# A change to a kernel

A Trainium2 kernel in Tile. Each change is traced through the code before it is run; then its result is given, and at the end why.

## The inputs

From the reference program:

~~~python
D_MODEL = 1024
BATCH = 1
SEQ = 1024
DEPTH = 1
DEC_BATCH = 1
DEC_SEQ = 256
PAST_LEN = 128
D_CONV = D_MODEL
CONV_WIDTH = 3
D_MLSTM = D_MODEL
N_MLSTM_HEADS = 4
HEAD_DIM = D_MLSTM // N_MLSTM_HEADS
CHUNK = 128
N_GATE_SLOTS = 4
D_IN = 4 * D_CONV + 5 * D_MLSTM + N_GATE_SLOTS * N_MLSTM_HEADS + 2 * D_MODEL
EPS = 1e-6
NEG_BIG = -1e30
kernel_name = "hybrid_conv_mlstm_bidir_encoder"
_drawn_inputs = setup_inputs
def setup_inputs(seed: int = 0) -> dict:
    key = jax.random.key(seed)
    ks = jax.random.split(key, 20)
    f32 = jnp.float32
    D = D_MODEL
    nrm = lambda k, shape, s: jax.random.normal(k, shape, f32) * s
    forget_base = 3.0 + jnp.linspace(0.0, 3.0, N_MLSTM_HEADS, dtype=f32)
    b_gates = jnp.stack([
        nrm(ks[0], (DEPTH, N_MLSTM_HEADS), 0.1),
        forget_base + nrm(ks[1], (DEPTH, N_MLSTM_HEADS), 0.1),
        nrm(ks[2], (DEPTH, N_MLSTM_HEADS), 0.1),
        forget_base + nrm(ks[3], (DEPTH, N_MLSTM_HEADS), 0.1),
    ], axis=1)
    return {
        "x_prompt": nrm(ks[4], (BATCH, SEQ, D), 1.0),
        "x_sample": nrm(ks[5], (DEC_BATCH, DEC_SEQ, D), 1.0),
        "c_prompt": nrm(ks[6], (BATCH, D), 1.0),
        "c_sample": nrm(ks[7], (DEC_BATCH, D), 1.0),
        "w_ada": nrm(ks[8], (DEPTH, D, 3 * D), 0.1 * D ** -0.5),
        "b_ada": nrm(ks[9], (DEPTH, 3 * D), 0.02),
        "norm_g": 1.0 + nrm(ks[10], (DEPTH, D), 0.02),
        "w_in": nrm(ks[11], (DEPTH, D, D_IN), D ** -0.5),
        "b_gates": b_gates,
        "conv_w": nrm(ks[12], (DEPTH, CONV_WIDTH, D_CONV), CONV_WIDTH ** -0.5),
        "conv_b": nrm(ks[13], (DEPTH, D_CONV), 0.02),
        "mh_norm_g": 1.0 + nrm(ks[14], (DEPTH, D_MLSTM), 0.02),
        "w_proj_conv": nrm(ks[15], (DEPTH, D_CONV, D), D_CONV ** -0.5),
        "w_proj_mlstm": nrm(ks[16], (DEPTH, D_MLSTM, D), D_MLSTM ** -0.5),
        "w_out": nrm(ks[17], (DEPTH, D, D), D ** -0.5),
        "final_norm_g": 1.0 + nrm(ks[18], (D,), 0.02),
    }
def setup_inputs(seed=0):
    import zlib
    import numpy as np
    out = dict(_drawn_inputs(seed))
    spreads = {}
    factors = {'b_ada': 6.929,
     'norm_g': 8.0,
     'b_gates': 4.101,
     'conv_b': 172.109,
     'mh_norm_g': 200.0,
     'w_proj_mlstm': 3.117,
     'final_norm_g': 22.149}
    for name, (base, spread) in spreads.items():
        noise = np.random.default_rng([zlib.crc32(name.encode()), seed]).standard_normal(out[name].shape)
        drawn = base * np.exp(spread * noise) if base else spread * noise
        out[name] = jnp.asarray(drawn.astype(out[name].dtype))
    for name, factor in factors.items():
        out[name] = (out[name] * factor).astype(out[name].dtype)
    return out
~~~

## The kernel

This version passes the check below. Parts that the changes do not touch are left out, as marked.

~~~python
from contextlib import ExitStack
from itertools import chain
import concourse.bass as bass
import concourse.tile as tile
from concourse import mybir
from concourse.masks import make_identity
from concourse._compat import with_exitstack
F32 = mybir.dt.float32
F32R = mybir.dt.float32r
AF = mybir.ActivationFunctionType
ALU = mybir.AluOpType
DRAM = bass.MemoryType.DRAM
PSUM = bass.MemoryType.PSUM
P = 128
# ... lines 15 to 17 left out
T = T0 + T1
NH = 4
HD = 256
NC = T // P
EPS = 1e-6
KSC = HD ** -0.5
# ... lines 24 to 28 left out
SEQS = [(0, 8), (8, 2)]
# ... lines 30 to 50 left out
    def buf(self, pool, shape, dt, tag, bufs, t=None):
        b = self.Buf(pool, shape, dt, tag, bufs, t)
        self.places.setdefault((id(pool), tag), []).append(b)
        return b
    def op(self, eng, us, f, r=(), w=(), after=(), low=False, slack=0.0):
        o = self.Op()
        o.eng, o.us, o.f, o.low, o.step, o.n, o.played, o.slack = eng, us, f, low, self.step, len(self.ops), False, slack
        o.before = set(after)
        for t in r:
            if t in self.writer:
                o.before.add(self.writer[t])
        for t in w:
            o.before.update(self.readers.get(t, ()))
            if t in self.writer:
                o.before.add(self.writer[t])
        for t in w:
            self.writer[t], self.readers[t] = o, []
        for t in r:
            if t not in w:
                self.readers.setdefault(t, []).append(o)
        o.before.discard(o)
        o.bufs = list(dict.fromkeys(b for t in (*r, *w) for b in (t if isinstance(t, tuple) else (t,)) if isinstance(b, self.Buf)))
        for b in o.bufs:
            b.users.append(o)
        self.ops.append(o)
        return o
# ... lines 77 to 79 left out
        after, count = {}, {}
# ... lines 81 to 161 left out
):
    nc = tc.nc
    V, A, G, PE = nc.vector, nc.scalar, nc.gpsimd, nc.tensor
# ... lines 165 to 174 left out
    const = ctx.enter_context(tc.tile_pool(name="const", bufs=1))
# ... lines 176 to 206 left out
    A.dma_start(rows[0:8, :], c_prompt.rearrange("a (r p) -> (a r) p", p=P))
    A.dma_start(rows[8:16, :], c_sample.rearrange("a (r p) -> (a r) p", p=P))
    A.dma_start(rows[RSH:RSH + 16, :], b_ada[0, 0:2 * D].rearrange("(r p) -> r p", p=P))
    A.dma_start(rows[RNG:RNG + 8, :], norm_g.rearrange("a (r p) -> (a r) p", p=P))
    A.dma_start(rows[RMH:RMH + 8, :], mh_norm_g.rearrange("a (r p) -> (a r) p", p=P))
    A.dma_start(rows[RCW:RCW + 24, :], conv_w.rearrange("a w (r p) -> (a w r) p", p=P))
    A.dma_start(rows[RCB:RCB + 8, :], conv_b.rearrange("a (r p) -> (a r) p", p=P))
# ... lines 214 to 222 left out
    gcol = const.tile([P, 4, 2, NH, NC], F32, name="gcol")
# ... lines 224 to 227 left out
    A.dma_start(b32[0:16, :], b_gates.rearrange("a s h -> (a s h)").rearrange("(x o) -> x o", o=1))
# ... lines 229 to 239 left out
    def split_w(pool, src, eng, shape=(P, 4, P)):
        wh = pool.tile(list(shape), F32R, tag="wh", name="wh")
        wl = pool.tile(list(shape), F32R, tag="wl", name="wl")
        A.copy(wh[:], src)
# ... lines 244 to 248 left out
    op, buf = board.op, board.buf
    hand = ctx.enter_context(ExitStack())
    hand.enter_context(tc.manual_schedule(engines={e.engine for e in (V, A, G, PE, nc.sync)}))
# ... lines 252 to 270 left out
    def split_op(src, r, shape=(P, 4, P)):
        wh, wl = (buf(wp, list(shape), F32R, nm, 4) for nm in ("wh", "wl"))
        op("ACT", .63, lambda: A.copy(wh[:], src()), r=r, w=[wh])
# ... lines 274 to 307 left out
    def both_parts(nm, src, ks=range(4)):
        for i in ks:
# ... lines 310 to 312 left out
            op("ACT", .73, lambda hi=hi, x=x: A.copy(hi(), x[:]), r=[(x, 0), (x, 1)], w=[bh])
# ... lines 314 to 319 left out
    def beginning():
# ... lines 321 to 331 left out
        def norm_x(cs):
            n, s = len(cs), slice(cs[0], cs[-1] + 1)
            sq = [("ssq", c) for c in cs]
            for c in cs:
                on_dve = c % 2 and c < 8
                (out, jt), (x, tok) = junks[on_dve], x_at[c]
                if on_dve:
                    op("DVE", 1.3, lambda c=c, x=x, out=out: V.tensor_tensor_reduce(
                        out=out(), in0=x(), in1=x(), op0=ALU.mult,
                        op1=ALU.add, scale=1.0, scalar=0.0, accum_out=ssq[:, c:c + 1]), r=[tok], w=[jt, ("ssq", c)])
                else:
                    op("ACT", 1.35, lambda c=c, x=x, out=out: A.activation(
                        out(), x(), AF.Square, bias=zero[:, 0:1], scale=1.0,
# ... lines 345 to 347 left out
            r, t = (const.tile([P, n], F32, name=f"{nm}{cs[0]}") for nm in ("rr", "rt"))
            op("ACT", .3, lambda: A.activation(r[:], ssq[:, s], AF.Sqrt, bias=zero[:, 0:1], scale=1.0), r=sq, w=[("rr", cs[0])])
# ... lines 350 to 355 left out
            op("DVE", 1.0, newton, r=[*sq, ("rr", cs[0])], w=[("rst", cs[0])])
            for c in cs:
                x, tok = x_at[c]
                op("DVE", .75, lambda c=c, x=x: V.tensor_scalar(out=x(), in0=x(), scalar1=rst[:, c:c + 1], scalar2=None,
                                                                op0=ALU.mult), r=[tok, ("rst", cs[0])], w=[tok])
        def turn_x(cs, kts):
            t0, tn = cs[0] * P, len(cs) * P
            l, smp = t0 // TH2, int(cs[0] > 7)
            for kt in kts:
                px = misc_buf()
                dst, d0 = xt[kt // 4, l][kt % 4], t0 % TH2
                def turn(px=px, kt=kt):
                    for j, c in enumerate(cs):
                        PE.transpose(px[:, j * P:(j + 1) * P], x_at[c][0]()[:, kt * P:(kt + 1) * P], ident[:])
                op("PE", .14 * len(cs), turn, r=[x_at[c][1] for c in cs], w=[px])
                sc, sh, tok = s1[:, kt, smp:smp + 1], shf[:, kt, smp:smp + 1], ("s1", kt // 4)
                if kt % 2 == (cs[0] in (3, 8)):
                    op("ACT", .37 + .1 * len(cs), lambda px=px, dst=dst, d0=d0, sc=sc, sh=sh: A.activation(
                        dst[:, d0:d0 + tn], px[:, :tn], AF.Identity, bias=sh, scale=sc), r=[px, tok], w=[(dst, int(d0 > 0))])
                else:
                    op("DVE", .39 + .1 * len(cs), lambda px=px, dst=dst, d0=d0, sc=sc, sh=sh: V.tensor_scalar(
# ... lines 377 to 379 left out
        op("ACT", 1.3, lambda: A.activation(ssq[:, 0:1], zero[:], AF.Sqrt, bias=zero[:, 0:1], scale=1.0), w=[("ssq", 0)])
# ... lines 381 to 392 left out
        def adaln(i):
# ... lines 394 to 406 left out
            for j in range(2):
                m, f = buf(cp, [P, 4, P], F32, "comb", 5), (V.tensor_copy, A.copy)[j]
# ... lines 409 to 432 left out
        for kt in lows:
            board.step = kt - 10
            for cs in GROUPS[:2]:
                turn_x(cs, [kt])
# ... lines 437 to 440 left out
        for kt in lows:
            board.step = kt - 2
            for cs in GROUPS[2:]:
                turn_x(cs, [kt])
        board.step = 2
        combine(B12, B12, B11)
        for kt in lows:
            board.step = -4 + kt
            for cs in GROUPS[:2]:
                turn_x(cs, [kt + 4])
            both_parts("b21", B21, [kt])
        for k in range(2, 12):
# ... lines 453 to 455 left out
            if k == 2:
                board.step = -6
                for kt in highs:
                    board.step = -6 + kt // 2 - 2
                    for cs in GROUPS[2:]:
                        turn_x(cs, [kt])
# ... lines 462 to 485 left out
    def tanh_half(out, in_):
        A.activation(out, in_, AF.Tanh, bias=zero[:, 0:1], scale=0.5)
# ... lines 488 to 502 left out
    class Strassen:
# ... lines 504 to 567 left out
        def e_11(self, acc):
# ... lines 569 to 571 left out
            op("ACT", .69, lambda: A.copy(two(p1()), acc[:, :, 0:TQ]), r=[acc], w=[p1.tok])
# ... lines 573 to 610 left out
    def go(k):
# ... lines 612 to 617 left out
        def mm(k_):
            wh, wl = w
            mh, ml = (MOV[mv][part][k_]() for part in range(2))
            for n, (st_, m_) in enumerate(((wh, mh), (wh, ml), (wl, mh))):
                for q in range(2):
                    PE.matmul(acc[:, q, 0:TQ], st_[:, k_, :], m_[:, q * TQ:(q + 1) * TQ],
                              start=k_ == 0 and n == 0, stop=k_ == 3 and n == 2)
        for k_ in range(4):
            op("PE", .84, lambda k_=k_: mm(k_), r=[*w, *((MOV_B[mv][part][k_]) for part in range(2))] + ([acc] if k_ else []),
# ... lines 627 to 644 left out
        to = {}
# ... lines 646 to 663 left out
    def conv_pairs(j):
        to = {}
# ... lines 666 to 699 left out
        def mul_cv(sl, last=False):
            def f(t):
                cv = Slice(to["cv"], sl)
                mul(cv, t)
                if last:
                    H = new_q()
                    op("ACT", .73, lambda: A.copy(H().bitcast(F32R), cv()), r=[cv.tok], w=[H.tok])
# ... lines 707 to 715 left out
    def by_tokens(dst, t, r0, l):
        vt = new_q()
        op("DVE", .85, lambda: V.transpose(vt(), t()), r=[t.tok], w=[vt.tok])
        for a in range(4):
            cs = slice(r0 + 32 * a, r0 + 32 * a + 32)
            store(80, dst[l * TH2:(l + 1) * TH2, cs].rearrange("(b i) j -> i b j", i=32),
                  lambda a=a: vt()[32 * a:32 * a + 32].rearrange("p (b j) -> p b j", j=32), [vt.tok])
    def head_pair(col, dst, h):
        def result(b, l):
            r0 = h * HD + b * P
# ... lines 726 to 731 left out
        return Strassen(col + h * HD, col + h * HD + P, result(0, 0), result(1, 0), result(0, 1), result(1, 1))
    def head_pairs(hs):
        return [head_pair(col, dst, h) for h in hs for col, dst in ((CK, kT_dr), (CV, None), (CQ, qT_dr))]
    pre_f, pre_i = (gcol[:, k].rearrange("p d h c -> p d (h c)") for k in range(2))
    def gate_inputs():
# ... lines 737 to 747 left out
        def gate_product(*terms):
            acc = buf(psX, [P, 2, 512], F32, "acc", 3)
            for i, (k0, mv) in enumerate(terms):
                def mm(i=i, k0=k0, mv=mv):
                    for k in range(4):
                        for n in range(2):
                            m = MOV[mv][n][k]()
                            for q in range(2):
                                PE.matmul(acc[0:32, q, 0:TQ], gw()[:, k0 + k, :], m[:, q * TQ:(q + 1) * TQ],
                                          start=i + k + n == 0, stop=i == len(terms) - 1 and k == 3 and n == 1)
                op("PE", 2.35, mm, r=[w, *MOV_B[mv][0], *MOV_B[mv][1]] + ([acc] if i else []), w=[acc], slack=2.0)
# ... lines 759 to 763 left out
        op("ACT", .69, lambda: A.activation(two(gb()[0:32, :]), head(first), AF.Identity, bias=b32[:, 0:1], scale=1.0),
# ... lines 765 to 784 left out
    def recurrences():
# ... lines 786 to 825 left out
        then("ACT", .4)(lambda: A.activation(e[:], e[:], AF.Exp, bias=zero[:, 0:1], scale=1.0))
# ... lines 827 to 887 left out
        def _():
            for (c0, n) in SEQS:
                for dst, src in ((d0, bl), (d1, sm)):
                    V.tensor_copy(hc(dst, 0)[:, :, c0 + 1:c0 + n], hc(src, 0)[:, :, c0:c0 + n - 1])
                    V.tensor_copy(hc(dst, 1)[:, :, c0:c0 + n - 1], hc(src, 1)[:, :, c0 + 1:c0 + n])
# ... lines 893 to 903 left out
        def kind(k):
            return gcol[:, k].rearrange("p d h c -> p d (h c)")
# ... lines 906 to 917 left out
        def _():
            for t, sc in ((kind(1), 1.0), (kind(2), -1.0), (kind(3), 1.0), (dv, 1.0)):
                A.activation(t, t, AF.Exp, bias=zero[:, 0:1], scale=sc)
# ... lines 921 to 948 left out
    def weights(i):
        gx = gcol[:, 0].rearrange("p d h c -> p d (h c)")
# ... lines 951 to 955 left out
        for d in range(2):
            for j in range(2):
                op("ACT", .39, lambda d=d, j=j: A.activation(abc()[:, d, j, :], abc()[:, d, j, :], AF.Exp,
                                                             bias=gx[:, d, 2 * i + j:2 * i + j + 1], scale=1.0),
# ... lines 960 to 993 left out
        advance(ends[n + 1])
    advance(ends[9])
    def first_y():
        res = []
        for n in range(2):
            res.append([buf(hp, [P, 4, TH2], F32R, ("b00", "b10")[n] + part, 1) for part in "HL"])
            for t, src in zip(res[-1], yc_dr):
                t.open = True
                for k in (0, 2):
                    load(640, lambda t=t, k=k: fp(t[:, k:k + 2]),
                         src[:].rearrange("(k p) t -> p k t", p=P)[:, 4 * n + k:4 * n + k + 2, 0:TH2], (), [(t, k)])
        return res
    third = {}
    for k in range(at[0], len(todo)):
        n, m = divmod(k - at[0], 7)
        board.step = k
        if n < KT and m == 0:
            third[n] = thirds(n)
        if n < KT and m == 6:
            third[n]()
        go(k)
    board.step = len(todo) - 4
    y_c = first_y()
    raws_c = [raw_tile() for _ in range(2)]
    for j, raw in enumerate(raws_c):
        load(512, lambda raw=raw: raw[:], wpc[:, 4 * j:4 * j + 4, 0:2 * P], (), [raw])
    board.step = len(todo) - 2
    ws_c = [[split_op(lambda raw=raw, m=m: raw[:, :, m * P:(m + 1) * P], [raw]) for raw in raws_c] for m in range(2)]
    for ws in ws_c:
        for w in ws:
            for b in w:
                b.open = True
    board.KB_US, board.FIRST = 385.0, 5.0
    board.play()
    board.KB_US, board.FIRST = Board.KB_US, Board.FIRST
    rstack.close()
    sstack.close()
    xstack.close()
    hstack.close()
    pstack.close()
    bstack = ctx.enter_context(ExitStack())
    psB = bstack.enter_context(tc.tile_pool(name="psB", bufs=3, space=PSUM))
    psM = bstack.enter_context(tc.tile_pool(name="psM", bufs=1, space=PSUM))
    thp = ctx.enter_context(tc.tile_pool(name="thp", bufs=3, side="right"))
    yq = ctx.enter_context(tc.tile_pool(name="yq", bufs=1))
    mstack = ctx.enter_context(ExitStack())
    qkv = mstack.enter_context(tc.tile_pool(name="qkv", bufs=1))
    def resident(shape, nm, n):
        res = []
        for pool, tag in ((yq, f"y{n}"), (qkv, f"o{n}")):
            res.append(buf(pool, shape, F32, tag, 1, pool.tile(shape, F32, tag=tag, name=nm)))
        return res
    qTs, kTs = resident([P, 2, T], "qT", 0), resident([P, 2, T], "kT", 1)
    vNs, kept = resident([P, NC, HD + 2], "vN", 2), resident([P, NC - 2, HD + 2], "kept", 3)
    ssqms, rstms = ([qkv.tile([P, NC], F32, name=f"{nm}{i}") for i in range(2)] for nm in ("ssqm", "rstm"))
    for i in range(2):
        G.memset(vNs[i][:, :, HD:HD + 1], 1.0)
        G.memset(vNs[i][:, :, HD + 1:HD + 2], 0.0)
    mp_ = mstack.enter_context(tc.tile_pool(name="ml", bufs=2))
    def slot(d, c):
        return c - (c > 7) if d else c - 1 - (c > 8)
    PIECES = ((0, 5), (5, 8), (8, 10))
    def piece(c):
        return 0 if c < 5 else 1 if c < 8 else 2
    def load_head(h, n, which="qkv"):
        i, (c0, c1) = h % 2, PIECES[n]
        hs, ts_ = slice(h * HD, (h + 1) * HD), slice(c0 * P, c1 * P)
        kb = 128 * (c1 - c0)
        if "v" in which:
            load(kb, lambda: vNs[i][:, c0:c1, 0:HD], v_dr[ts_, hs].rearrange("(c p) d -> p c d", p=P), (), [(vNs[i], n)], h > 0)
        for nm, t, src in (("q", qTs[i], qT_dr), ("k", kTs[i], kT_dr)):
            if nm in which:
                load(kb, lambda t=t: t[:, :, ts_], src[hs, ts_].rearrange("(b p) t -> p b t", p=P), (), [(t, n)], h > 0)
    class Sweep:
        def __init__(self, h, d, p):
            self.h, self.d, self.i, self.p, self.C = h, d, h % 2, p, None
            self.order, self.first, self.has_state, self.has_query = [], set(), set(), set()
            for c0, n in SEQS[::1 - 2 * d]:
                cs = list(range(c0, c0 + n))[::1 - 2 * d]
                self.order += cs
# ... lines 1074 to 1079 stand in the diff
            i, C = self.i, self.C
            pq = buf(psM, [P, 512], F32, "qc", 1)
# ... lines 1082 to 1093 stand in the diff
            op("ACT", .51, lambda: A.activation(wv[:], vNs[i][:, c, :], AF.Copy, bias=0.0,
                                                scale=gcol[:, 3, self.d, h, c:c + 1]), r=[(vNs[i], n)], w=[wv])
            pu = buf(psM, [P, 2, 512], F32, "u", 1)
            def mm():
                for db in range(2):
                    PE.matmul(pu[:, db, 0:HD + 2], k[:, db * P:(db + 1) * P], wv[:], start=True, stop=True)
            op("PE", .88, mm, r=[k, wv], w=[pu])
            C0 = self.C
            C1 = self.C = buf(mp_, [P, 2, HD + 2], F32, f"C{self.p}", 2)
            if c in self.first:
                op("DVE", .7, lambda: V.tensor_copy(C1[:], pu[:, :, 0:HD + 2]), r=[pu], w=[C1])
            else:
                op("DVE", .76, lambda: V.scalar_tensor_tensor(
                    out=C1[:], in0=C0[:], scalar=decay[:, self.d, h, c:c + 1], in1=pu[:, :, 0:HD + 2],
                    op0=ALU.mult, op1=ALU.add), r=[pu, C0], w=[C1])
    class Pairs:
        def __init__(self, h, g, d):
            self.h, self.i, self.g, self.d = h, h % 2, g, d
            self.abc = buf(mp_, [P, 2, 2, P], F32, "abc", 3)
            self.qcf = buf(mp_, [P, 2, HD + 2], F32, "qcf", 3)
            self.den, self.r = (buf(mp_, [P, 2, 2], F32, nm, 3) for nm in ("den", "r"))
            self.og = buf(mp_, [P, 2, 2 * P], F32, "og", 3)
            load(256, lambda: self.abc[:].rearrange("p d j s -> p (d j s)"), ex_dr[(h * NC + g) // 2], (),
                 [(self.abc, 0), (self.abc, 1)])
            load(256, lambda: self.og[:], og_dr[h * HD:(h + 1) * HD, g * P:(g + 2) * P].rearrange("(b p) t -> p b t", p=P),
                 (), [(self.og, 0), (self.og, 1)])
        def inter(self, c):
            return lambda: self.qcf[:, c - self.g, :], (self.qcf, c - self.g)
        @staticmethod
        def alone(d, c):
            c0, n = SEQS[c >= 8]
            return c == (c0 + n - 1 if d else c0)
        def scores(self, c):
            i, j, h, g = self.i, c - self.g, self.h, self.g
            abc, den, r, qcf = self.abc, self.den, self.r, self.qcf
            tsl = slice(c * P, (c + 1) * P)
            pS = buf(psB, [P, 512], F32, "misc", 3)
            def mm():
                for kd in range(2):
                    PE.matmul(pS[:, 0:P], qTs[i][:, kd, tsl], kTs[i][:, kd, tsl], start=kd == 0, stop=kd == 1)
            op("PE", .45, mm, r=[(qTs[i], piece(c)), (kTs[i], piece(c))], w=[pS])
            def weigh(d):
                inter = 0.0
                if not self.alone(d, c):
                    inter = qcf[:, j, HD:HD + 1] if d == self.d else kept[i][:, slot(d, c), HD:HD + 1]
                V.tensor_tensor_reduce(out=abc[:, d, j, :], in0=pS[:, 0:P], in1=abc[:, d, j, :], op0=ALU.mult,
                                       op1=ALU.add, scale=KSC, scalar=inter, accum_out=den[:, j, d:d + 1])
            for d in (1 - self.d, self.d):
                tok = [] if self.alone(d, c) else [(qcf, j) if d == self.d else (kept[i], c)]
                op("DVE", .43, lambda d=d: weigh(d), r=[pS, (abc, j)] + tok, w=[(den, j, d), (abc, j)])
        def factors(self):
            den, r, h, g = self.den, self.r, self.h, self.g
            def f():
                V.scalar_tensor_tensor(out=r[:], in0=den[:], scalar=-1.0,
                                       in1=gcol[:, 2, :, h, g:g + 2].rearrange("p d j -> p j d"),
                                       op0=ALU.mult, op1=ALU.max)
                V.tensor_tensor(out=r[:], in0=r[:], in1=den[:], op=ALU.max)
                V.reciprocal(r[:], r[:])
            op("DVE", .6, f, r=[(den, j, d) for j in range(2) for d in range(2)], w=[r])
        def values(self, c):
            i, j = self.i, c - self.g
            abc, r, qcf = self.abc, self.r, self.qcf
            Pt, Ps = (buf(mp_, [P, P], F32, nm, 2) for nm in ("Pt", "Ps"))
            op("ACT", .39, lambda: A.activation(Pt[:], abc[:, 0, j, :], AF.Copy, bias=0.0, scale=r[:, j, 0:1]),
               r=[r, (abc, j)], w=[Pt])
            op("DVE", .46, lambda: V.scalar_tensor_tensor(out=Pt[:], in0=abc[:, 1, j, :], scalar=r[:, j, 1:2], in1=Pt[:],
                                                          op0=ALU.mult, op1=ALU.add), r=[r, (abc, j), Pt], w=[Pt])
            pT = buf(psB, [P, 512], F32, "misc", 3)
            op("PE", .15, lambda: PE.transpose(pT[:, 0:P], Pt[:], ident[:]), r=[Pt], w=[pT])
            op("ACT", .27, lambda: A.copy(Ps[:], pT[:, 0:P]), r=[pT], w=[Ps])
            pv = buf(psB, [P, 512], F32, "misc", 3)
            op("PE", .5, lambda: PE.matmul(pv[:, :HD], Ps[:], vNs[i][:, c, :HD], start=True, stop=True),
               r=[Ps, (vNs[i], piece(c))], w=[pv])
            d, dk = self.d, 1 - self.d
            fresh = not self.alone(d, c)
            def one():
                V.scalar_tensor_tensor(out=qcf[:, j, :HD], in0=qcf[:, j, :HD], scalar=r[:, j, d:d + 1], in1=pv[:, :HD],
                                       op0=ALU.mult, op1=ALU.add)
            def two_():
                V.scalar_tensor_tensor(out=qcf[:, j, :HD], in0=kept[i][:, slot(dk, c), :HD], scalar=r[:, j, dk:dk + 1],
                                       in1=qcf[:, j, :HD] if fresh else pv[:, :HD], op0=ALU.mult, op1=ALU.add)
# ... lines 1175 to 1178 left out
            junk = buf(mp_, [P, HD], F32, "junk", 1)
            op("ACT", .7, lambda: A.activation(junk[:], qcf[:, j, :HD], AF.Square, bias=zero[:, 0:1], scale=1.0,
                                               accum_out=ssqms[i][:, c:c + 1]), r=[(qcf, j)], w=[junk, ("ssq", i, c)])
        def finish(self):
# ... lines 1183 to 1185 left out
            r, t = (buf(mp_, [P, 2], F32, nm, 2) for nm in ("rs_r", "rs_t"))
            op("DVE", .18, lambda: V.tensor_scalar(out=sv, in0=sv, scalar1=1.0 / HD, scalar2=EPS, op0=ALU.mult, op1=ALU.add),
               r=sq, w=sq)
            op("ACT", .3, lambda: A.activation(r[:], sv, AF.Sqrt, bias=zero[:, 0:1], scale=1.0), r=sq, w=[r])
# ... lines 1190 to 1196 left out
            for j in range(2):
                hm = (lambda j=j: qcf[:, j, :HD])
                op("ACT", .46, lambda hm=hm, j=j: A.activation(hm(), hm(), AF.Copy, bias=0.0, scale=rv[:, j:j + 1]),
                   r=[(qcf, j), ("rstm", i, g)], w=[(qcf, j)])
            for db in range(2):
# ... lines 1202 to 1209 left out
                r0 = h * HD + db * P
# ... lines 1211 to 1229 left out
    class Filler:
# ... lines 1231 to 1235 left out
                b.open = False
        def load_w(self, m):
            m4 = m % 4
            raws = self.raws[m] = [buf(wp, [P, 4, 2 * P], F32, "raw", 3) for _ in range(2)]
            for j, raw in enumerate(raws):
                load(512, lambda raw=raw: raw[:], wpc[:, 4 * j:4 * j + 4, 2 * m4 * P:(2 * m4 + 2) * P], (), [raw])
        def split(self, i):
            self.ws[i] = []
            for raw in self.raws[i // 2]:
                wh, wl = (buf(wp, [P, 4, P], F32R, nm, 4) for nm in ("wh", "wl"))
                src = (lambda raw=raw: raw[:, :, i % 2 * P:(i % 2 + 1) * P])
                op("ACT", .63, lambda wh=wh, src=src: A.copy(wh[:], src()), r=[raw], w=[wh])
                op("POOL", 1.36, lambda wh=wh, wl=wl, src=src: G.tensor_tensor(out=wl[:], in0=src(), in1=fp(wh[:]),
                                                                               op=ALU.subtract), r=[raw, wh], w=[wl])
                self.ws[i].append((wh, wl))
        def load_y(self, b):
            t0 = HBS[b][0]
            self.y[b] = []
            for n in range(2):
                self.y[b].append([buf(hp, [P, 4, TH2], F32R, ("b00", "b10")[n] + part, 1) for part in "HL"])
                for t, src in zip(self.y[b][-1], yc_dr):
                    for k in (0, 2):
                        load(640, lambda t=t, k=k: fp(t[:, k:k + 2]),
                             src[:].rearrange("(k p) t -> p k t", p=P)[:, 4 * n + k:4 * n + k + 2, t0:t0 + TH2], (), [(t, k)], True)
        def unit(self, after):
            u = self.at
            if u == len(self.units):
                return
            self.at += 1
            b, n, q = self.units[u]
            i = u // 2
            if q == 0:
                if 0 < i < 2 * KT - 1:
                    self.split(i + 1)
                if i % 2 == 0 and i < 2 * KT - 2:
                    self.load_w(i // 2 + 1)
                if i == KT:
                    self.load_y(1)
                t0 = HBS[b][0]
                self.th[i] = buf(thp, [P, TH2], F32, "th", 3)
                load(320, lambda i=i: self.th[i][:], th_dr[n * P:(n + 1) * P, t0:t0 + TH2], (), [(self.th[i], 0), (self.th[i], 1)])
            acc = buf(psM, [P, 512], F32, "acc", 2)
            y, ws, th = self.y[b], self.ws[i], self.th[i]
            qs = slice(q * TQ, (q + 1) * TQ)
            def mm(part):
                for kt in range(2 * part, 2 * part + 2):
                    wh, wl = (w[:, kt % 4, :] for w in ws[kt // 4])
                    yH, yL = (t[:, kt % 4, qs] for t in y[kt // 4])
                    PE.matmul(acc[:, :TQ], wh, yH, start=kt == 0, stop=False)
                    PE.matmul(acc[:, :TQ], wh, yL, start=False, stop=False)
                    PE.matmul(acc[:, :TQ], wl, yH, start=False, stop=kt == KT - 1)
            for part in range(4):
                ops = [*ws[part // 2], *((t, part % 2 * 2) for t in y[part // 2])]
                op("PE", .88, lambda part=part: mm(part), r=ops + ([acc] if part else []), w=[acc], low=u >= 18,
                   after=after if part == 0 else ())
            op("DVE", .48, lambda: times_1p(th[:, qs], th[:, qs], acc[:, :TQ]), r=[acc, (th, q)], w=[(th, q)])
            if q == 1:
                t0 = HBS[b][0]
                op("SP", 320, lambda: dma(zc_dr[n * P:(n + 1) * P, t0:t0 + TH2], th[:]), r=[(th, 0), (th, 1)], w=[("zc", n, b)])
    def first_ym(n):
        y = [buf(yq, [P, 4, TH2], F32R, f"y{2 * n + part}", 1) for part in range(2)]
        v = ym_dr[:].rearrange("(k p) t -> p k t", p=P)
        for k in range(4):
            raw = buf(thp, [P, TH2], F32, "th", 3)
            kt = 4 * n + k
            load(320, lambda raw=raw, kt=kt: raw[:], v[:, kt, TH2:T], [("ym", kt // 2, g, kt % 2) for g in (4, 6, 8)], [raw])
            op("ACT", .8, lambda raw=raw, k=k: A.copy(y[0][:, k], raw[:]), r=[raw], w=[(y[0], k)])
            op("DVE", .9, lambda raw=raw, k=k: V.tensor_tensor(out=y[1][:, k], in0=raw[:], in1=fp(y[0][:, k]),
                                                               op=ALU.subtract), r=[raw, (y[0], k)], w=[(y[1], k)])
        return y
    fills = Filler()
    PACE = [min(4 + s, 12) if s < 10 else 12 + (s - 9) * 4 // 7 if s < 17 else 16 if s < 21 else min(17 + (s - 21) * 13 // 28, 30) if s < 50 else 32
            for s in range(10 * NH + 15)]
    one, two_ = ([Sweep(h, (h < 2) ^ p, p) for h in range(NH)] for p in range(2))
    prs = {}
    def second(s):
        h, i = divmod(s - 10, 10)
        return (h, two_[h].order[i], i) if 0 <= h < NH else (None, None, None)
    DOWN, UP = (2, 1, 0), (0, 1, 2)
    for s in range(10 * NH + 15):
# ... lines 1316 to 1322 stand in the diff
        h, i = divmod(s, 10)
        mark = len(board.ops)
        if h < NH:
            c, d = one[h].order[i], one[h].d
            one[h].query(c, lambda h=h, c=c, d=d: kept[h % 2][:, slot(d, c), :], (kept[h % 2], c))
# ... lines 1328 to 1335 stand in the diff
        if h is not None:
            g = c - c % 2
            if i % 2 == 0:
                prs[h, g] = Pairs(h, g, two_[h].d)
            two_[h].query(c, *prs[h, g].inter(c))
            two_[h].state(c)
            prs[h, g].scores(c)
            if i % 2:
                prs[h, g].factors()
        h, c, i = second(s - 2)
        if h is not None:
            prs[h, c - c % 2].values(c)
        h, c, i = second(s - 4)
# ... lines 1349 to 1355 stand in the diff
            fills.unit(after)
        if s == 45:
            ym0 = [first_ym(0)]
    ym0.append(first_ym(1))
    board.play()
    ym0 = [[[b.t for b in y] for y in ym0]]
    hand.close()
    mstack.close()
    bstack.close()
    yr = ctx.enter_context(tc.tile_pool(name="yr", bufs=1, side="right"))
    def load_y(src, t0):
        v = src[:].rearrange("(k p) t -> p k t", p=P)
        res = []
        for n in range(2):
            yH, yL = (yq.tile([P, 4, TH2], F32R, tag=f"y{2 * n + part}", name="y") for part in range(2))
            for k in range(0, 4, 2):
                raw = yr.tile([P, 2, TH2], F32, tag="yraw", name="yraw")
                dma(raw[:], v[:, 4 * n + k:4 * n + k + 2, t0:t0 + TH2])
                A.copy(yH[:, k:k + 2], raw[:])
                V.tensor_tensor(out=yL[:, k:k + 2], in0=raw[:], in1=fp(yH[:, k:k + 2]), op=ALU.subtract)
            res.append((yH, yL))
        return res
    psD = ctx.enter_context(tc.tile_pool(name="psD", bufs=8, space=PSUM))
    wo_p = ctx.enter_context(tc.tile_pool(name="wo", bufs=2))
    ep = ctx.enter_context(tc.tile_pool(name="ep", bufs=2))
    mgp = ctx.enter_context(tc.tile_pool(name="mgp", bufs=1))
    gbc = [mgp.tile([P, D], F32, name=f"gbc{s}") for s in range(2)]
    fng = mgp.tile([P, D], F32, name="fng")
    def acc_d():
        return psD.tile([P, 512], F32, tag="acc", name="accd")
    def merge(t0, y, mH, mL):
        for n, q, acc in proj_y(wpm, y, acc_d):
            if q == 0:
                th = thp.tile([P, TH2], F32, tag="th", bufs=3, name="th")
                zc = ep.tile([P, TH2], F32, tag="zc", name="zc")
                dma(th[:], th_dr[D + n * P:D + (n + 1) * P, t0:t0 + TH2])
                dma(zc[:], zc_dr[n * P:(n + 1) * P, t0:t0 + TH2])
            qs = slice(q * TQ, (q + 1) * TQ)
            times_1p(th[:, qs], th[:, qs], acc[:, :TQ])
            V.tensor_tensor(out=th[:, qs], in0=th[:, qs], in1=zc[:, qs], op=ALU.add)
            mh, ml = (m[n // 4][:, n % 4, qs] for m in (mH, mL))
            A.copy(mh, th[:, qs])
            V.tensor_tensor(out=ml, in0=th[:, qs], in1=fp(mh), op=ALU.subtract)
    def finish(c0, last, mH, mL):
        n5 = range(TH2 // P)
        ob = mgp.tile([P, 5, D], F32, tag="ob", name="ob")
        ssq = ep.tile([P, 5, 2], F32, tag="ssq", name="ssq")
        ms = ep.tile([P, 5], F32, tag="ms", name="ms")
        for j in n5:
            dma(ob[:, j, :], x_rows(c0 + j))
        def product_o(pd, half, ws, j):
            ts_ = slice(j * P, (j + 1) * P)
            for k in range(4):
                kt = 4 * half + k
                sH, sL = mH[half][:, k, ts_], mL[half][:, k, ts_]
                PE.matmul(pd, sH, ws[0][:, k, :], start=kt == 0, stop=False)
                PE.matmul(pd, sH, ws[1][:, k, :], start=False, stop=False)
                PE.matmul(pd, sL, ws[0][:, k, :], start=False, stop=kt == KT - 1)
        def residual(pd, j, n2):
            ns = slice(n2 * 512, (n2 + 1) * 512)
            t = ep.tile([P, 4 * P], F32, tag="t", name="t")
            V.tensor_tensor(out=t[:], in0=pd, in1=gbc[0 if c0 + j < 8 else 1][:, ns], op=ALU.mult)
            V.tensor_tensor(out=ob[:, j, ns], in0=ob[:, j, ns], in1=t[:], op=ALU.add)
            A.activation(t[:], ob[:, j, ns], AF.Square, bias=zero[:, 0:1], scale=1.0,
                         accum_out=ssq[:, j, n2:n2 + 1])
            G.tensor_tensor(out=ob[:, j, ns], in0=ob[:, j, ns], in1=fng[:, ns], op=ALU.mult)
        def part_sums():
            V.tensor_scalar(out=ms[:], in0=ssq[:, :, 0], scalar1=1.0 / D, scalar2=EPS, op0=ALU.mult, op1=ALU.add)
        def norm_out(j0, j1):
            n, js = j1 - j0, slice(j0, j1)
            v, r, t = ms[:, js], *(ep.tile([P, n], F32, tag=f"n{i}", name=f"n{i}")[:] for i in range(2))
            V.scalar_tensor_tensor(out=v, in0=ssq[:, js, 1], scalar=1.0 / D, in1=v, op0=ALU.mult, op1=ALU.add)
            A.activation(r, v, AF.Sqrt, bias=zero[:, 0:1], scale=1.0)
            V.reciprocal(r, r)
            if n == 1:
                V.scalar_tensor_tensor(out=t, in0=r, scalar=r, in1=v, op0=ALU.mult, op1=ALU.mult)
            else:
                V.tensor_tensor(out=t, in0=r, in1=r, op=ALU.mult)
                V.tensor_tensor(out=t, in0=t, in1=v, op=ALU.mult)
            V.tensor_scalar(out=t, in0=t, scalar1=-0.5, scalar2=1.5, op0=ALU.mult, op1=ALU.add)
            V.tensor_tensor(out=r, in0=t, in1=r, op=ALU.mult)
            for j in range(j0, j1):
                rj = r[:, j - j0:j - j0 + 1]
                if last and j == 4:
                    hs = slice(0, D // 2), slice(D // 2, D)
                    V.tensor_scalar(out=ob[:, j, hs[0]], in0=ob[:, j, hs[0]], scalar1=rj, scalar2=None, op0=ALU.mult)
                    A.activation(ob[:, j, hs[1]], ob[:, j, hs[1]], AF.Copy, bias=0.0, scale=rj)
                    for cs in hs:
                        dma(y_rows(c0 + j)[:, cs], ob[:, j, cs])
                else:
                    V.tensor_scalar(out=ob[:, j, :], in0=ob[:, j, :], scalar1=rj, scalar2=None, op0=ALU.mult)
                    dma(y_rows(c0 + j), ob[:, j, :])
        def weights_o(n2, half):
            wh, wl = (wo_p.tile([P, 4, 4 * P], F32R, tag=nm, name=nm) for nm in ("wh", "wl"))
            for m in range(2):
# ... lines 1451 to 1453 left out
                A.copy(wh[:, :, ms_], raw[:])
# ... lines 1455 to 1510 left out
~~~

## The check

Each version is built for the chip and then run in the instruction-level simulator with its race detector on. The run must end, and the outputs must be finite and agree with the reference within bounds. A version can fail by a data race, a semaphore race, a deadlock, NaN or inf, wrong values, a read of memory that it has not written, or a refusal by the build. The simulator fills memory that was never written with NaN and refuses most reads of bytes that still belong to an earlier tile. Tile gives a tile its slot at its first write; tiles of one tag take their slots in the order in which the code first writes them, while other ready work may be reordered; a deadlock over slots is found when the kernel is built.

## Change 1, to the kernel above

~~~diff
--- before.py
+++ after.py
@@ -1074,6 +1074,8 @@
                 self.has_state.update(cs[:-1])
                 self.has_query.update(cs[1:])
                 self.first.add(cs[0])
+                if n == 2:
+                    self.short = cs
         def query(self, c, dst, tok):
             if c not in self.has_query:
                 return
@@ -1082,12 +1084,30 @@
             def mm():
                 for kd in range(2):
                     PE.matmul(pq[:, 0:HD + 2], qTs[i][:, kd, c * P:(c + 1) * P], C[:, kd, :], start=kd == 0, stop=kd == 1)
-            op("PE", .88, mm, r=[(qTs[i], piece(c)), C], w=[pq])
+            if c == self.short[1]:
+                w, c0 = self.w, self.short[0]
+                op("PE", .46, lambda: PE.matmul(pq[:, 0:HD + 2], w[:, 0:P], vNs[i][:, c0, :], start=True, stop=True),
+                   r=[w, (vNs[i], piece(c0))], w=[pq])
+            else:
+                op("PE", .88, mm, r=[(qTs[i], piece(c)), C], w=[pq])
             op("ACT", .47, lambda: A.activation(dst(), pq[:, 0:HD + 2], AF.Copy, bias=0.0,
                                                 scale=gcol[:, 1, self.d, self.h, c:c + 1]), r=[pq], w=[tok])
+        def crossed(self, c):
+            i, t = self.i, self.short[1]
+            pu, self.w = buf(psM, [P, 2, 512], F32, "u", 1), buf(mp_, [P, HD + 2], F32, "wv", 4)
+            w = self.w
+            def mm():
+                for kd in range(2):
+                    PE.matmul(pu[:, 0, 0:P], kTs[i][:, kd, c * P:(c + 1) * P], qTs[i][:, kd, t * P:(t + 1) * P],
+                              start=kd == 0, stop=kd == 1)
+            op("PE", .45, mm, r=[(kTs[i], piece(c)), (qTs[i], piece(t))], w=[pu])
+            op("ACT", .29, lambda: A.activation(w[:, 0:P], pu[:, 0, 0:P], AF.Copy, bias=0.0,
+                                                scale=gcol[:, 3, self.d, self.h, c:c + 1]), r=[pu], w=[w])
         def state(self, c):
             if c not in self.has_state:
                 return
+            if c == self.short[0]:
+                return self.crossed(c)
             i, n, h = self.i, piece(c), self.h
             k, wv = buf(mp_, [P, HD], F32, "k", 6), buf(mp_, [P, HD + 2], F32, "wv", 4)
             load(128, lambda: k[:], kn_dr[c * P:(c + 1) * P, h * HD:(h + 1) * HD], (), [k])
@@ -1316,7 +1336,7 @@
         board.step = s
         if s == 0:
             fills.unit(())
-            load_head(0, 2, "v")
+            load_head(0, 2)
         h, c, i = second(s - 3)
         if h is not None and h + 2 < NH and c in (5, 7, 9):
             load_head(h + 2, (5, 7, 9).index(c))
@@ -1328,8 +1348,8 @@
             one[h].state(c)
         if s == 0:
             fills.unit(())
-            for n in DOWN:
-                load_head(0, n, "q" if n == 2 else "qv")
+            for n in DOWN[1:]:
+                load_head(0, n, "qv")
             fills.unit(())
             fills.unit(())
         h, c, i = second(s)
@@ -1349,7 +1369,7 @@
         if h is not None and i % 2 == 0:
             prs[h, c - c % 2].finish()
         if s in (3, 5):
-            for h, n in ((0, 0), (1, 2), (1, 1)) if s == 3 else ((1, 0), (0, 1), (0, 2)):
+            for h, n in ((0, 0), (1, 2), (1, 1)) if s == 3 else ((1, 0), (0, 1)):
                 load_head(h, n, "qkv" if h else "k")
         after = [o for o in board.ops[mark:] if o.eng == "PE"][:1]
         while fills.at < PACE[s]:
~~~

### Trace

1. Diff in order.
 - `Sweep.__init__`: stores `self.short = cs` for the two-chunk sequence (chunks 8, 9).
 - `query`: for the second short chunk, one matmul of `self.w` against `vNs` replaces `qTs` x `C`; it writes `pq` (tag "qc", 1 bank).
 - `crossed` (new): takes tag "u" (2 banks, 1 buffer) and tag "wv" (4 buffers), and reads `kTs`, `qTs` and `gcol[:, 3]`.
 - `state`: diverts the first short chunk to `crossed`, so no "k", "C0" or "C1" tile is taken there.
 - `s == 0`: `load_head(0, 2)` loads q, k and v; the following loop covers pieces 1 and 0 only.
 - `s == 5`: the `(0, 2)` "k" load is dropped.

2. `short` by hand. With d=0, SEQS gives (0,8) then (8,2), so order is 0..9 and short = [8, 9]. With d=1 the list is reversed and each range is reversed, so order is 9, 8, 7..0 and short = [9, 8]. Both sequences are visited in every `__init__`, so `self.short` always exists. `has_state` takes cs[:-1] and `has_query` takes cs[1:], so short[0] reaches `state` and short[1] reaches `query`. No chunk of the long sequence equals 8 or 9, so the long path is unaffected.

3. Is `self.w` set before `query` reads it? In the driver a sweep calls `query(c)` and then `state(c)` each step. For d=1 at i=0, `query(9)` returns at `if c not in self.has_query` and `state(9)` sets `self.w`; at i=1, `query(8)` reads it. For d=0 the same occurs at i=8 and i=9. The local `w, c0 = self.w, self.short[0]` is captured by the lambda, so later heads, which are other Sweep objects, cannot alter it.

4. Is a missing `C` a problem? For d=1, `query(8)` reads `self.C` as None, since no state has been made. Only `mm` would index it, and `mm` is not played on this branch; the new `r` list has no C. Next, chunk 7 is in `first`, so `state(7)` copies `pu` and never touches `C0`. For d=0, chunk 8 leaves the C of chunk 6 unused, and chunk 9 has no state. No reader of an unset state remains.

5. Is the algebra right? Old: C[d,:] = sum over s of k[s,d] * g3[s] * v[s,:], and pq[t,:] = sum over d of q[t,d] * C[d,:]. New: `kTs[:, kd, c]` is stationary and `qTs[:, kd, t]` moving, so pu[s,t] = sum over d of k[s,d] q[t,d] over kd = 0, 1 (start at 0, stop at 1). The copy scales row s, the partition, by `gcol[:, 3, d, h, c]`, the same column that scaled `wv` rows. Then `w[:, 0:P]` stationary gives pq[t,:] = sum over s of w[s,t] * v[s,:]. A matmul computes lhsT.T @ rhs, as the Trainium skill's TensorE page says, so both transposes fall right. Chunk 8 or 9 was in `first`, so no decay factor is lost. The query factor `gcol[:, 1]` is still applied in the unchanged ACT copy. Columns HD and HD+1 come from the memsets 1.0 and 0.0, as they did through `wv`.

6. Might `kn_dr` carry a scale that `kT_dr` lacks? The printed `by_tokens` only transposes and stores, with no factor. The call in lines 726 to 731 is left out and is not guessed at. `scores` applies KSC to q·k itself, while the old query used the same `qTs`; any KSC in the gate columns serves both forms. Nothing printed shows a difference.

7. Operand legality. `pu[:, 0, 0:P]` is 128 fp32, inside one bank; `pq[:, 0:HD + 2]` is 258 fp32, 1032 bytes of a 2 KiB bank. Stationary operands are 128 x 128 and the moving width is 128 or 258, at most 512. All are F32. ACT reads PSUM and writes SBUF with a [P,1] scale, as the old `query` copy does. The group in `pu` opens with start=True and is closed before the ACT read. Only the 128 columns of `w` and `pu` that were written are read, so the NaN in the rest is not touched.

8. Loads for head 0. At s=0 the loads of q, k and v piece 2 are recorded before `one[0].state(9)`, which reads (kTs[0],2) and (qTs[0],2). Step 1's `query(8)` reads (vNs[0],2). Chunk 7 at step 2 needs v piece 1, then q: loaded by `DOWN[1:]` = (1, 0) with "qv". Key pieces 0 and 1 come at s=3 and s=5, and the first `scores` of head 0 is at s=10. Key piece 2 is already there, so dropping `(0, 2)` leaves no gap.

9. Other heads. Head 1 starts at s=10 with chunk 9; `load_head(1, 2)` with qkv is recorded at s=3. Head 2 has d=0 in sweep one, so `crossed(8)` is at s=28; its piece 2 is recorded when `second(s - 3)` gives c=9, at s=22. Head 3 needs it at s=38 and it is recorded at s=32. `two_` sweeps follow ten steps later on the same data.

10. Does a reload overwrite data still wanted by the new readers? Head 0's `two_` has d=0: `crossed(8)` at s=18, the new v read at s=19, `values(9)` at s=21, and the piece-2 load at s=22. `op` adds `self.readers.get(t, ())` to `before` for the writer, and the new reads are registered under `(kTs[i], piece(c))`, `(qTs[i], piece(t))` and `(vNs[i], piece(c0))`. Chunks 8 and 9 are both piece 2. `first_ym(0)` at s=45 reuses y0 and y1, the last head-2 readers being recorded by about s=42, and users of those Bufs now include the new ops.

11. Can "wv" with 4 buffers lock up now that `w` lives into the next step? Take s=18: `one[1]` makes one wv (chunk 1) and `two_[0]` makes w. At s=19, `one[1]`'s last chunk 0 has no state, and `two_[0].query(9)` reads w. A fifth allocation comes in step 20 or after, past that read in code order. At s=28 `one[2]` makes w, `two_[1]` makes another; both are read at s=29. At most two long-lived w tiles exist, leaving two slots.

12. Could queue order cross slots? `crossed` writes "u" from PE, ACT reads it, and its `w` then feeds PE; the query waits on w and the single "qc" bank, whose holder ends with an ACT copy into `qcf` or `kept`. Neither destination waits on a later "wv" or "u" tile in code order, so the printed dependencies have no cycle. The playing loop, lines 77 to 161, is left out; out-of-order readiness under one tag already arises for "misc", where pS, pT and pv have different depths, so w's added PE dependence is not a new kind.

13. PE and ACT neighbours. The new PE write to "u" and the ACT read share a bank; tokens `pu` and `w` chain them, and Tile adds the semaphores from the accesses themselves. The removed short-state ops took with them the `k` load, the `wv` scaling and the DVE copy into C; nothing else reads those tiles. `after` picks the first PE op past `mark`; at s=0 that is now `crossed`'s matmul, still an earlier op.

14. Weighing: no fault was found. The riskiest new access is `crossed` at s=0 reading `kTs[0]` piece 2, closed by `load_head(0, 2)` recorded just before it. Remaining doubt lies in the unseen scheduler and the unseen storing of `kn_dr`. The forecast is that the version passes.

Verdict before the run: it passes the check (chance of passing: 88 in 100).

### Result

The version passed the check. It also gave the right result on a Trainium2 chip.

## Why change 1 passed

A near version read memory that it had not written, or went out of bounds:

~~~text
RuntimeError: Attempt to read data for sbuf tensor kT_11825 (id: 1278) accessed memory that's potentially conflicting with
  - xt_1066 (line 45, id: 142)
~~~

From that version to this one:

~~~diff
--- before.py
+++ after.py
@@ -1337,5 +1337,5 @@
         if s == 0:
             fills.unit(())
-            load_head(0, 2, "v")
+            load_head(0, 2)
         h, c, i = second(s - 3)
         if h is not None and h + 2 < NH and c in (5, 7, 9):
@@ -1349,6 +1349,6 @@
         if s == 0:
             fills.unit(())
-            for n in DOWN:
-                load_head(0, n, "qk" if n == 2 else "qv")
+            for n in DOWN[1:]:
+                load_head(0, n, "qv")
             fills.unit(())
             fills.unit(())
~~~

The easiest place to break was the start. At s=0, `one[0]` has d=1 and order 9, 8, 7..0, so `state(9)` returns `self.crossed(9)`, whose matmul reads `kTs[0]` and `qTs[0]` in piece 2. The old `state` read neither.

The deciding rule comes from the code. `op` makes a reader wait only for a writer already recorded (`if t in self.writer`), so a load recorded later gives the reader no edge. That later load is instead put behind the read, through `self.readers.get(t, ())`. In the passing version `load_head(0, 2)` records q, k and v of piece 2 before `one[h].state(c)`.

The near version had `load_head(0, 2, "v")` there and loaded "qk" for n == 2 only after that call. Its message names a read of `kT_11825` whose bytes conflict with `xt_1066`, an earlier tile. The message does not name the instruction, but the two differing places move just the q and k loads of head 0's piece 2, and `crossed(9)` is the only reader of `kTs[0]` recorded before the near version's load. The later short-sequence steps have their loads recorded first: head 2 at s=22 for a use at s=28, head 3 at s=32 for s=38.

The trace in hindsight. Step 8 decided it: the piece-2 loads are recorded before `one[0].state(9)`, exactly the order the near version lacked for q and k. Steps 5, 9, 10 and 11 recount correctly. Step 6 left the call that builds `kn_dr` unseen, and step 12 left the playing loop unseen and leaned on "misc" by analogy. The pass settles both doubts for this build in the simulator, and the chip's right result settles the scale of `kn_dr` there too. The near version on a chip: not run.

To carry over. When a change makes an early step read a resident tile that was first used many steps later, check that the tile's load is recorded before that first read, because a dependency table filled in recording order gives no edge from a later load.
